# A change to a kernel

A Trainium2 kernel in Tile. Each change is traced through the code before it is run; then its result is given, and at the end why.

## The inputs

From the reference program:

~~~python
D_MODEL = 1024
BATCH = 1
SEQ = 2048
DEPTH = 2
CTX_LEN = 256
GRID_W = 64
Q_BLOCK = 128
ROPE_THETA = 10000.0
EPS = 1e-6
A_HEAD_DIM = 128
A_HEADS = D_MODEL // (2 * A_HEAD_DIM)
A_KV_HEADS = A_HEADS // 2
A_WIDTH = A_HEADS * A_HEAD_DIM
A_KV_WIDTH = A_KV_HEADS * A_HEAD_DIM
B_HEAD_DIM = 64
B_HEADS = D_MODEL // (4 * B_HEAD_DIM)
B_QK_WIDTH = B_HEADS * 2 * B_HEAD_DIM
B_WIDTH = B_HEADS * 2 * B_HEAD_DIM
ATTN_WIDTH = A_WIDTH + B_WIDTH
KV_COLS = 2 * A_KV_WIDTH + B_QK_WIDTH + B_WIDTH
ATTN_IN_COLS = KV_COLS + A_WIDTH + B_QK_WIDTH + ATTN_WIDTH
F_GROUPS = 4
F_WIDTH = D_MODEL
F_GROUP_DIM = F_WIDTH // F_GROUPS
N_ATTN_LAYERS = (DEPTH + 1) // 2
N_FOURIER_LAYERS = DEPTH // 2
kernel_name = "hybrid_gqa_diffattn_fourier_dit"
_drawn_inputs = setup_inputs
def setup_inputs(seed: int = 0) -> dict:
    key = jax.random.key(seed)
    ks = jax.random.split(key, 24)
    nrm = lambda k, shape: jax.random.normal(k, shape, dtype=jnp.float32)
    D = D_MODEL
    return {
        "x": nrm(ks[0], (BATCH, SEQ, D)),
        "c": nrm(ks[1], (BATCH, D)),
        "ctx": nrm(ks[2], (BATCH, CTX_LEN, D)),
        "c_ctx": nrm(ks[3], (D,)),
        "ada_w": nrm(ks[4], (DEPTH, D, 3 * D)) * (0.5 * D ** -0.5),
        "ada_b": nrm(ks[5], (DEPTH, 3 * D)) * 0.01,
        "norm_g": 1.0 + 0.02 * nrm(ks[6], (DEPTH, D)),
        "attn_in_w": nrm(ks[7], (N_ATTN_LAYERS, D, ATTN_IN_COLS)) * D ** -0.5,
        "attn_qn_g": 1.0 + 0.02 * nrm(ks[8], (N_ATTN_LAYERS, A_HEAD_DIM)),
        "attn_kn_g": 1.0 + 0.02 * nrm(ks[9], (N_ATTN_LAYERS, A_HEAD_DIM)),
        "lam_q1": 0.1 * nrm(ks[10], (N_ATTN_LAYERS, B_HEAD_DIM)),
        "lam_k1": 0.1 * nrm(ks[11], (N_ATTN_LAYERS, B_HEAD_DIM)),
        "lam_q2": 0.1 * nrm(ks[12], (N_ATTN_LAYERS, B_HEAD_DIM)),
        "lam_k2": 0.1 * nrm(ks[13], (N_ATTN_LAYERS, B_HEAD_DIM)),
        "attn_subln_g": 1.0 + 0.02 * nrm(ks[14], (N_ATTN_LAYERS, 2 * B_HEAD_DIM)),
        "attn_out_w": nrm(ks[15], (N_ATTN_LAYERS, ATTN_WIDTH, D)) * ATTN_WIDTH ** -0.5,
        "fourier_in_w": nrm(ks[16], (N_FOURIER_LAYERS, D, 2 * F_WIDTH)) * D ** -0.5,
        "fourier_out_w": nrm(ks[17], (N_FOURIER_LAYERS, F_WIDTH, D)) * F_WIDTH ** -0.5,
        "final_g": 1.0 + 0.02 * nrm(ks[18], (D,)),
    }
def setup_inputs(seed=0):
    import zlib
    import numpy as np
    out = dict(_drawn_inputs(seed))
    spreads = {}
    factors = {'ctx': 4.33,
     'c_ctx': 2.81,
     'ada_b': 6.892,
     'norm_g': 8.0,
     'attn_qn_g': 8.0,
     'attn_kn_g': 8.0,
     'lam_q1': 64.0,
     'lam_k1': 4.906,
     'lam_q2': 64.0,
     'lam_k2': 43.656,
     'attn_subln_g': 31.72,
     'final_g': 8.408}
    for name, (base, spread) in spreads.items():
        noise = np.random.default_rng([zlib.crc32(name.encode()), seed]).standard_normal(out[name].shape)
        drawn = base * np.exp(spread * noise) if base else spread * noise
        out[name] = __import__('jax').numpy.asarray(drawn.astype(out[name].dtype))
    for name, factor in factors.items():
        out[name] = (out[name] * factor).astype(out[name].dtype)
    return out
~~~

## The kernel

This version passes the check below. Parts that the changes do not touch are left out, as marked.

~~~python
import math
from contextlib import ExitStack
import numpy as np
import concourse.bass as bass
import concourse.tile as tile
from concourse import mybir
from concourse.masks import make_identity
from concourse._compat import with_exitstack
F32 = mybir.dt.float32
F32R = mybir.dt.float32r
AF = mybir.ActivationFunctionType
ALU = mybir.AluOpType
AX = mybir.AxisListType
PSUM = bass.MemoryType.PSUM
DRAM = bass.MemoryType.DRAM
P = 128
D = 1024
KT = D // P
N = 2048
C = 256
L = N + C
NT = N // P
LT = L // P
G = 512
NG = N // G
EPS = 1e-6
LAM0 = 0.8 - 0.6 * math.exp(-0.3 * 0)
# ... lines 28 to 37 stand in the diff
        nc.scalar.copy(hi, src)
    elif hi_eng is nc.gpsimd:
        nc.gpsimd.tensor_scalar(out=hi, in0=src, scalar1=1.0, scalar2=1.0, op0=ALU.mult, op1=ALU.mult)
    else:
        (hi_eng or nc.vector).tensor_copy(hi, src)
    (lo_eng or nc.vector).tensor_tensor(out=lo, in0=src, in1=hi.bitcast(F32), op=ALU.subtract)
def mm3(nc, out, lh, ll, rh, rl, start, stop):
    nc.tensor.matmul(out, lh, rh, start=start, stop=False)
    nc.tensor.matmul(out, lh, rl, start=False, stop=False)
    nc.tensor.matmul(out, ll, rh, start=False, stop=stop)
P2PAIRS = 8
P2HEADS = 4
P2K = 13
P2T = 6
P2TAIL = {"Z5'": ("*0",), "H6'": ("*1",), "L5'": ("+0",), "H8'": ("*2",), "L8'": ("+1",), "L9'": ("+2",)}
P2SEG = ((0, 512), (512, 512), (1024, 512), (1536, 512), (2048, 256))
P2ORDER = """
    S00 H2' S01 E52' L2' T3' E53' M00 S02 F1'' M01 E54' S03 M02 H3' S04 M03 T4' P0' M04 H4' X5' C0 L3' P1'
    E00 L4' T5' E01 X4' S10 Y5' Z5' E02 S11 M10 E03 S12 M11 Q'' E04 S13 M12 H5' S14 M13 T6' P2' M14 H6' C1
    L5' P3' E10 L6' T7' E11 S20 H7' T8' M20 E12 S21 L7' P4' H8' M21 E13 S22 T9' L8' E14 S23 H9' M22 O'' M23
# ... lines 58 to 62 left out
""".split()
# ... lines 64 to 66 left out
def block_kernel(ctx: ExitStack, tc: tile.TileContext, a):
    nc = tc.nc
    V, S, T, Q = nc.vector, nc.scalar, nc.tensor, nc.gpsimd
    ld = nc.sync.dma_start
    st = nc.scalar.dma_start
    const = ctx.enter_context(tc.tile_pool(name="const", bufs=1))
    small = ctx.enter_context(tc.tile_pool(name="small", bufs=4))
    dram = ctx.enter_context(tc.tile_pool(name="dram", bufs=1, space=DRAM))
    def dt_(name, shape):
        return dram.tile(shape, F32, name=name, tag=name)
    kA_d = dt_("kA", [P, 2, L])
    kB_d = dt_("kB", [P, 4, 2, L])
    qA_d = dt_("qA", [P, 4, N])
    qB_d = dt_("qB", [P, 4, N])
    vA_d = dt_("vA", [P, 2, LT, P])
    vB_d = dt_("vB", [P, 4, LT, P])
    g1_d = [dt_(f"g1{i}", [P, N]) for i in range(8)]
    o_d = [dt_(f"o{i}", [P, N]) for i in range(8)]
    g2_d = [dt_(f"g2{i}", [P, N]) for i in range(8)]
# ... lines 86 to 91 stand in the diff
    make_identity(nc, ident)
    ones = const.tile([P, P], F32, name="ones")
    V.memset(ones, 1.0)
    epst = const.tile([P, 1], F32, name="epst")
    V.memset(epst, EPS)
    adab = const.tile([P, 2, 24], F32, name="adab")
    ld(adab, a["adab"])
    ngc = const.tile([P, 2, KT], F32, name="ngc")
    ld(ngc, a["ngc"])
    qng = const.tile([P, P], F32, name="qng")
    ld(qng, a["qn_g"].partition_broadcast(P))
    kng = const.tile([P, P], F32, name="kng")
    ld(kng, a["kn_g"].partition_broadcast(P))
    subc = const.tile([P, 1], F32, name="subc")
    ld(subc, a["subln"])
    lams = const.tile([P, 2], F32, name="lams")
    with tc.tile_pool(name="lamb", bufs=1, reuse_waits="tile", side="right") as lamb:
        lamv = lamb.tile([P, 256], F32, name="lamv")
        ld(lamv, a["lamv"].partition_broadcast(P))
        lamp = lamb.tile([P, 128], F32, name="lamp")
        V.tensor_tensor(out=lamp, in0=lamv[:, 0:128], in1=lamv[:, 128:256], op=ALU.mult)
        V.tensor_reduce(out=lams, in_=lamp.rearrange("p (a b) -> p a b", a=2), axis=AX.X, op=ALU.add)
    lame = const.tile([P, 2], F32, name="lame")
    S.activation(lame, lams, AF.Exp)
    nlam = const.tile([P, 1], F32, name="nlam")
    V.tensor_tensor(out=nlam, in0=lame[:, 1:2], in1=lame[:, 0:1], op=ALU.subtract)
    V.tensor_scalar(out=nlam, in0=nlam, scalar1=-LAM0, scalar2=None, op0=ALU.add)
    lam0 = const.tile([P, 1], F32, name="lam0")
    V.tensor_scalar(out=lam0, in0=nlam, scalar1=0.0, scalar2=None, op0=ALU.mult)
    V.tensor_scalar(out=nlam, in0=nlam, scalar1=LAM_MAX, scalar2=-LAM_MAX, op0=ALU.min, op1=ALU.max)
    V.tensor_tensor(out=nlam, in0=nlam, in1=lam0, op=ALU.add)
    V.tensor_scalar(out=qng, in0=qng, scalar1=P ** -0.5, scalar2=None, op0=ALU.mult)
    subs = const.tile([P, 1], F32, name="subs")
    V.tensor_scalar(out=subs, in0=subc, scalar1=(1.0 - LAM0), scalar2=None, op0=ALU.mult)
# ... lines 126 to 132 left out
        V.tensor_tensor(out=m, in0=col[:, 0:16, 0], in1=col[:, 0:16, 1], op=ALU.add)
        V.tensor_tensor(out=shift[:, i, :], in0=m[:, 0:8], in1=adab[:, l, 0:8], op=ALU.add)
        V.tensor_tensor(out=gs[:, i, :], in0=m[:, 8:16], in1=adab[:, l, 8:16], op=ALU.add)
        V.scalar_tensor_tensor(out=gs[:, i, :], in0=gs[:, i, :], scalar=1.0, in1=ngc[:, l, :],
                               op0=ALU.add, op1=ALU.mult)
# ... lines 138 to 141 left out
        V.scalar_tensor_tensor(out=junk, in0=aw, scalar=1.0, in1=cb[:, h * 512:(h + 1) * 512],
                               op0=ALU.mult, op1=ALU.mult, accum_out=out)
    def rstd(ss, n, inv):
        m = small.tile([P, n], F32, name="rm", tag=f"rm{n}")
        V.tensor_scalar(out=m, in0=ss, scalar1=inv, scalar2=EPS, op0=ALU.mult, op1=ALU.add)
# ... lines 147 to 149 left out
        V.reciprocal(out=r, in_=y)
        t = small.tile([P, n], F32, name="rt", tag=f"rt{n}")
        V.tensor_tensor(out=t, in0=r, in1=r, op=ALU.mult)
        V.tensor_tensor(out=t, in0=t, in1=m, op=ALU.mult)
        V.tensor_scalar(out=t, in0=t, scalar1=-0.5, scalar2=1.5, op0=ALU.mult, op1=ALU.add)
        r2 = small.tile([P, n], F32, name="rr2", tag=f"rs{n}")
        V.tensor_tensor(out=r2, in0=r, in1=t, op=ALU.mult)
# ... lines 157 to 159 left out
        S.activation(junk, x, AF.Square, accum_out=ss)
        r = rstd(ss, 1, 1.0 / D)
        V.tensor_scalar(out=out, in0=x, scalar1=r, scalar2=None, op0=ALU.mult)
    def startup(pool, grp, pp, cb):
        rc = pool.tile([P, 2, 257], F32, name="rc")
# ... lines 165 to 199 left out
    with ExitStack() as ph:
        pp = ph.enter_context(tc.tile_pool(name="p1ps", bufs=4, reuse_waits="tile", space=PSUM))
        lnp = ph.enter_context(tc.tile_pool(name="p1ln", bufs=2, reuse_waits="tile", side="right"))
        grp = ph.enter_context(tc.tile_pool(name="p1g", bufs=3, reuse_waits="tile"))
        cb = lnp.tile([P, D], F32, name="cb", tag="cb", bufs=1)
        ld(cb, a["cc"][0].partition_broadcast(P))
        S.activation(cb, cb, AF.Silu)
        wp = ph.enter_context(tc.tile_pool(name="p1w", bufs=2, reuse_waits="tile"))
        with tc.tile_pool(name="p0", bufs=1, reuse_waits="tile", side="right") as p0:
            startup(p0, grp, pp, cb)
        vvp = ph.enter_context(tc.tile_pool(name="p1v", bufs=3, reuse_waits="tile"))
        wk = ph.enter_context(tc.tile_pool(name="p1k", bufs=2, reuse_waits="tile", side="right"))
        def load_group(src, tiles, mi):
            hi = grp.tile([P, KT, G], F32R, name="ghi", tag="ghi")
            lo = grp.tile([P, KT, G], F32R, name="glo", tag="glo")
            for i, t in enumerate(tiles):
# ... lines 216 to 219 left out
                for b in range(2):
                    tr = pp.tile([P, 4, P], F32, name="tr", tag="tr", bufs=3)
# ... lines 222 to 224 left out
                    for k in range(4):
                        kt = 4 * b + k
                        S.activation(h[:, k, :], tr[:, k, :], AF.Identity,
                                     bias=shift[:, mi, kt:kt + 1], scale=gs[:, mi, kt:kt + 1])
                    sl = (slice(None), slice(4 * b, 4 * b + 4), slice(i * P, (i + 1) * P))
                    split(nc, hi[sl], lo[sl], h)
            return hi, lo
        def load_w(col):
            ph_, pl_ = [], []
            for q in range(4):
                raw = wp.tile([P, 2, 512], F32, name="wraw", tag="wraw", bufs=2)
                ld(raw, a["w_in"][q * 2 * P:(q + 1) * 2 * P, col:col + 512].rearrange("(k p) c -> p k c", p=P))
                hi = wp.tile([P, 2, 512], F32R, name="whi", tag="whi", bufs=5)
                lo = wp.tile([P, 2, 512], F32R, name="wlo", tag="wlo", bufs=5)
# ... lines 239 to 242 left out
        def load_rope(t, kind):
            w, src = (256, a["ropeA"]) if kind in ("kva", "qa") else (128, a["ropeB"])
# ... lines 245 to 274 left out
        def put_T(src, dsts, t, stack=False):
            nh = 2 if dsts is kA_d else 4
            tr = pp.tile([P, 4, P], F32, name="tr", tag="tr", bufs=3)
            for h in range(nh):
                T.transpose(tr[:, h, :], src[:, h * P:(h + 1) * P], ident)
            if stack:
                hi = wk.tile([P, 4, P], F32R, name="kTh", tag="qT", bufs=2)
                lo = wk.tile([P, 4, P], F32R, name="kTl", tag="qT", bufs=2)
# ... lines 283 to 322 left out
            tr = pp.tile([P, 4, P], F32, name="tr", tag="tr", bufs=3)
# ... lines 324 to 337 left out
        for half in range(2):
# ... lines 339 to 351 left out
                            ps = pp.tile([P, 512], F32, name="mm", tag="mm", bufs=5)
# ... lines 353 to 356 left out
                            o = vvp.tile([P, 512], F32, name="sg", tag="vv")
# ... lines 358 to 364 left out
                        ps = pp.tile([P, 512], F32, name="mm", tag="mm", bufs=5)
# ... lines 366 to 376 left out
        def steps(self, pool):
            view = lambda t: t.rearrange("p (h g t) -> p g h t", h=4, g=NG)[:, self.g0:self.g1]
            flat = lambda t: t.rearrange("p (g h t) -> p g h t", h=4, t=4)
            w, lim, msk, m, r = [pool.tile([P, self.n], F32, name=nm, tag=nm, bufs=1)
                                 for nm in ("fw", "flim", "fmsk", "fm", "fr")]
            self.r = r
            yield V.tensor_scalar(out=flat(w), in0=view(s1all), scalar1=OSCALE, scalar2=None, op0=ALU.mult)
            yield V.tensor_scalar(out=flat(m), in0=view(ssall), scalar1=1.0 / P, scalar2=None, op0=ALU.mult)
            yield V.tensor_tensor(out=w, in0=w, in1=w, op=ALU.mult)
            yield V.tensor_scalar(out=lim, in0=w, scalar1=F32_MAX, scalar2=None, op0=ALU.mult)
            yield V.scalar_tensor_tensor(out=m, in0=w, scalar=EPS, in1=m, op0=ALU.mult, op1=ALU.add)
            yield S.activation(r, m, AF.Sqrt)
            yield V.tensor_tensor(out=flat(msk), in0=view(ssall), in1=flat(lim), op=ALU.is_le)
            yield V.reciprocal(out=r, in_=r)
            for _ in range(2):
                yield V.tensor_tensor(out=w, in0=r, in1=r, op=ALU.mult)
                yield V.tensor_tensor(out=w, in0=w, in1=m, op=ALU.mult)
                yield V.tensor_scalar(out=w, in0=w, scalar1=-0.5, scalar2=1.5, op0=ALU.mult, op1=ALU.add)
                yield V.tensor_tensor(out=r, in0=r, in1=w, op=ALU.mult)
            yield V.scalar_tensor_tensor(out=r, in0=r, scalar=OSCALE, in1=msk, op0=ALU.mult, op1=ALU.mult)
        def put(self, pool, ps):
            T.transpose(ps[0:self.n, 0:P], self.r, ident)
            rows = pool.tile([self.n, P], F32, name="frow", tag="frow", bufs=1)
            V.tensor_copy(rows, ps[0:self.n, 0:P])
            self.r = None
            for g in range(self.g0, self.g1):
                ld(s1_d[g], rows[(g - self.g0) * 16:(g - self.g0 + 1) * 16, :])
    with ExitStack() as ph:
        pp = ph.enter_context(tc.tile_pool(name="p2ps", bufs=1, reuse_waits="tile", space=PSUM))
        qp = ph.enter_context(tc.tile_pool(name="p2q", bufs=2, reuse_waits="tile", side="right"))
        kp = ph.enter_context(tc.tile_pool(name="p2k", bufs=P2K, reuse_waits="tile", side="right"))
        ep = ph.enter_context(tc.tile_pool(name="p2e", bufs=7, reuse_waits="tile"))
        tp = ph.enter_context(tc.tile_pool(name="p2t", bufs=P2T, reuse_waits="tile"))
        vp = ph.enter_context(tc.tile_pool(name="p2v", bufs=14, reuse_waits="tile"))
        KP = L // 3
        QT = 256
        SEG = P2SEG
        CH = [(0, 512), (512, 256), (768, 256), (1024, 512), (1536, 512), (2048, 256)]
        def load_split(pool, src, name, eng=(None, None)):
            hs, ls = [], []
            for i in range(3):
                lo = pool.tile([P, KP], F32R, name=name + "l", tag="kv")
                ld(lo.bitcast(F32), src[:, i * KP:(i + 1) * KP])
                hi = pool.tile([P, KP], F32R, name=name + "h", tag="kv")
# ... lines 421 to 439 left out
        class Task:
            def __init__(self, n, terms, pair, prev):
                self.n, self.terms, self.pair, self.prev, self.segs = n, terms, pair, prev, []
            def S(self, i):
# ... lines 444 to 459 left out
            def C(self):
                self.nm = small.tile([P, 1], F32, name="nm", tag="nm")
                V.tensor_reduce(out=self.nm, in_=self.m3, axis=AX.X, op=ALU.max, negate=True)
            def E(self, i):
# ... lines 464 to 477 left out
            def Y(self):
                self.rs = small.tile([P, 1], F32, name="rs", tag="rs")
# ... lines 480 to 489 left out
            def tail(self, op, i):
                sg = slice(int(i) * KP, (int(i) + 1) * KP)
# ... lines 492 to 495 left out
            def scale(self, eng, by, onto=None):
                for i in range(3):
                    sg = slice(i * KP, (i + 1) * KP)
# ... lines 499 to 502 left out
        class Pair:
# ... lines 504 to 509 left out
            def Q(self):
                self.sq = tp.tile([P, 256], F32, name="sq", tag="sq", bufs=2)
                S.activation(self.sq, self.o, AF.Square, scale=OSCALE)
            def O(self, ms):
# ... lines 514 to 518 left out
        class Item:
            def __init__(self, pair, j):
                self.p, self.j = pair, j
            def T(self):
                self.tr = pp.tile([P, 2, 2, P], F32, name="ptr", tag="ptr", bufs=2)
                for k in range(2):
                    for i in range(2):
                        kt = 2 * self.j + k
                        T.transpose(self.tr[:, k, i, :], self.p.es[i][:, kt * P:(kt + 1) * P], ident)
            def H(self):
                self.th = tp.tile([P, 2, 256], F32R, name="th", tag="th")
                S.copy(self.th, self.tr.rearrange("p k i q -> p k (i q)"))
            def L(self):
                self.tl = tp.tile([P, 2, 256], F32R, name="tl", tag="tl")
                V.tensor_tensor(out=self.tl, in0=self.tr.rearrange("p k i q -> p k (i q)"),
                                in1=self.th.bitcast(F32), op=ALU.subtract)
            def P(self):
# ... lines 536 to 539 left out
                for k in range(2):
                    kt = 2 * self.j + k
# ... lines 542 to 558 left out
        steps = [(h, pr) for h in range(P2HEADS) for pr in range(P2PAIRS)]
# ... lines 560 to 563 left out
        def begin(n):
# ... lines 565 to 571 left out
            pa = Pair(hd.get("vA"), o_d[h], pr * QT, None)
            pb = Pair(hd.get("vB"), o_d[4 + h], pr * QT, h * NT + 2 * pr)
# ... lines 574 to 580 left out
        with tc.manual_schedule(engines=P2MANUAL):
            for n in range(len(steps) + 2):
                for word in P2ORDER:
# ... lines 584 to 597 left out
                    elif op == "O":
                        sums.append(pairs[2 * step + 1])
                        if n >= len(steps):
                            sums.pop().O(pp.tile([P, 512], F32, name="ms", tag="ptr", bufs=2))
                    else:
                        getattr(pairs[2 * step + 1], op)()
                    if word == "S20" and n == 0:
                        load_values(0)
                        pairs[0].v, pairs[1].v = hd["vA"], hd["vB"]
                    if n == len(steps):
                        for part in P2TAIL.get(word, ()):
                            tasks[-1].tail(*part)
                        if op == "L" and step == n - 1:
                            next(rest, None)
                            if not next(rest, None) and early.r is not None:
# ... lines 613 to 620 stand in the diff
            cs = slice(c * 512, (c + 1) * 512)
            for kt in order:
                raw = pool.tile([P, 512], F32, name="wr", tag="wr", bufs=4)
                ld(raw, src[kt * P:(kt + 1) * P, cs])
                if l:
                    Q.tensor_tensor(out=raw, in0=raw, in1=gate[:, cs], op=ALU.mult)
                h = pools[c].tile([P, 512], F32R, name=f"w{l}h{kt}{c}", tag=f"h{kt}{c}", bufs=1)
                lo = pools[c].tile([P, 512], F32R, name=f"w{l}l{kt}{c}", tag=f"l{kt}{c}", bufs=1)
                split(nc, h, lo, raw, S, lo_eng[c])
                res[c].append((h, lo))
        return res, None if l else gate
    def out_proj(pp, lp, us, wg, x, add):
        w, gate = wg
        for c in range(2):
            cs = slice(c * 512, (c + 1) * 512)
            for i in range(4):
                ps = pp.tile([P, 512], F32, name="mm", tag="mm", bufs=5)
                ts_ = slice(i * P, (i + 1) * P)
                for k in range(KT):
                    mm3(nc, ps, us[k][0][:, ts_], us[k][1][:, ts_], *w[c][k], k == 0, k == KT - 1)
                if gate is not None:
                    t = lp.tile([P, 512], F32, name="gx", tag="gx", bufs=2)
                    V.tensor_tensor(out=t, in0=ps, in1=gate[:, cs], op=ALU.mult)
                    ps = t
                add.tensor_tensor(out=x[i][:, cs], in0=ps, in1=x[i][:, cs], op=ALU.add)
                if c == 1:
                    yield i
# ... lines 648 to 659 stand in the diff
            for b in range(2):
                tr = pp.tile([P, 4, P], F32, name="tr", tag="tr", bufs=3)
                for k in range(4):
                    T.transpose(tr[:, k, :], xn[:, (4 * b + k) * P:(4 * b + k + 1) * P], ident)
                h = lp.tile([P, 4, P], F32, name="h2", tag="h2")
                for k in range(4):
                    kt = 4 * b + k
                    S.activation(h[:, k, :], tr[:, k, :], AF.Identity,
                                 bias=shift[:, 2, kt:kt + 1], scale=gs[:, 2, kt:kt + 1])
                st(h2_d[:, 4 * b:4 * b + 4, t * P:(t + 1) * P], h)
        for g in TOKEN_GROUPS:
            cs = slice(g * G, (g + 1) * G)
            us = []
            for b in range(KT):
                o = op.tile([P, G], F32, name="ol", tag="ol")
# ... lines 675 to 685 stand in the diff
                    V.tensor_tensor(out=u, in0=u, in1=rc, op=ALU.mult)
                h = up.tile([P, G], F32R, name="uh", tag="uh")
                l = up.tile([P, G], F32R, name="ul", tag="ul")
                split(nc, h, l, u, S)
# ... lines 690 to 698 stand in the diff
                ld(x, a["x"][(4 * g + i) * P:(4 * g + i + 1) * P, :])
                xs.append(x)
            for i in out_proj(pp, lp, us, wres, xs, Q):
                st(x1_d[4 * g + i], xs[i])
                second_mod(xs[i], 4 * g + i)
# ... lines 704 to 739 stand in the diff
                        if half == 0 and op is ALU.add:
                            Q.tensor_copy(h34[:, kt:kt + 1], b_[:, 0:1])
# ... lines 742 to 748 stand in the diff
                ph_, pl_ = [], []
                for q in range(4):
                    raw = wp.tile([P, 2, CW], F32, name="wraw", tag="wraw", bufs=2)[:, :, 0:w]
                    for k in range(2):
                        kt = 2 * q + k
                        if ci < 2:
                            ld(raw[:, k, :], wur_d[kt][:, ci * CW:ci * CW + w])
                        else:
                            ld(raw[:, k, :], a["wg2"][kt * P:(kt + 1) * P, (ci - 2) * 512:(ci - 1) * 512])
                    hi = wp.tile([P, 2, CW], F32R, name="whi", tag="whi", bufs=5)[:, :, 0:w]
                    lo = wp.tile([P, 2, CW], F32R, name="wlo", tag="wlo", bufs=5)[:, :, 0:w]
                    split(nc, hi, lo, raw, Q)
                    ph_ += [hi[:, 0, :], hi[:, 1, :]]
                    pl_ += [lo[:, 0, :], lo[:, 1, :]]
                return ph_, pl_
            def quarter(row, dst, n, w, blocks):
                tr = pp.tile([P, 512], F32, name="qtr", tag="qtr", bufs=2)
                for i, (c, cw) in enumerate(blocks):
                    T.matmul(tr[0:cw, i:i + 1], row[0:1, c:c + cw], ones[0:1, 0:1], start=True, stop=True)
                V.tensor_copy(dst, tr[0:n, 0:w])
# ... lines 769 to 775 stand in the diff
                        ps = pp.tile([P, 512], F32, name="mm", tag="mm", bufs=5)
                        cs = slice(c, c + w)
# ... lines 778 to 795 stand in the diff
                        ps = pp.tile([P, 512], F32, name="mm", tag="mm", bufs=5)
                        for kt in range(KT):
                            mm3(nc, ps[0:1, 0:w], h4h[:, kt:kt + 1], h4l[:, kt:kt + 1],
                                whi[kt][:, c:c + w], wlo[kt][:, c:c + w], kt == 0, kt == KT - 1)
                        V.tensor_copy(row[:, c:c + w], ps[0:1, 0:w])
# ... lines 801 to 830 stand in the diff
        FM4 = fp.tile([P, 4], F32, name="FM4")
# ... lines 832 to 906 stand in the diff
            cs = slice(g * G, (g + 1) * G)
            side = (0, 1, 1, 0)[g]
            us = []
            gy = lp.tile([4, G], F32, name="gy", tag="gy")
            for b in range(4):
                ld(gy[b:b + 1, :], g2_d[4 + b][0:1, cs])
            uy = lp.tile([4, G], F32, name="uy", tag="uy")
            V.tensor_tensor(out=uy, in0=Y[:, side, :], in1=gy, op=ALU.mult)
            if g >= 2:
                V.tensor_tensor(out=uy[:, 0:1], in0=Y4, in1=gy[:, 0:1], op=ALU.mult)
# ... lines 917 to 923 stand in the diff
                if g >= 2:
                    V.tensor_tensor(out=u[:, 0:1], in0=f4[:, b % 4:b % 4 + 1], in1=gt[:, 0:1], op=ALU.mult)
                if b >= 4:
                    ld(u[0:1, :], uy[b - 4:b - 3, :])
                h = up.tile([P, G], F32R, name="uh", tag="uh")
                l = up.tile([P, G], F32R, name="ul", tag="ul")
                split(nc, h, l, u, S)
                us.append((h, l))
            xs = []
            for i in range(4):
                x = xp.tile([P, D], F32, name="xr", tag="xr")
                ld(x, x1_d[4 * g + i])
                xs.append(x)
            for i in out_proj(pp, lp, us, wres, xs, V):
                y = lp.tile([P, D], F32, name="y", tag="y", bufs=2)
                ss = small.tile([P, 1], F32, name="ss", tag="ss")
                S.activation(y, xs[i], AF.Square, accum_out=ss)
# ... lines 941 to 948 stand in the diff
def _rope_tables():
    pos = _perm()
    rows, cols = (pos // 64).astype(np.float32), (pos % 64).astype(np.float32)
    out = []
    for dim in (128, 64):
        q = dim // 4
        inv = (np.float32(10000.0) ** (-np.arange(q, dtype=np.float32) / np.float32(q))).astype(np.float32)
        ang = np.stack([rows[:, None] * inv, cols[:, None] * inv], 1).astype(np.float32)
        c, s = np.cos(ang).astype(np.float32), np.sin(ang).astype(np.float32)
        out.append(np.stack([c, c], 2).reshape(N, dim))
        out.append(np.stack([-s, s], 2).reshape(N, dim))
    return np.ascontiguousarray(np.concatenate(out, 1))
def _round12(x):
# ... lines 962 to 971 stand in the diff
    for nm, t in (("c", np.cos(ang)), ("s", np.sin(ang))):
        t[(k % (N // 2) == 0) if nm == "s" else (k % (N // 2) == N // 4)] = 0.0
        t = t / math.sqrt(N)
        h = _round12(t)
        out["dft_" + nm + "h"] = h.astype(np.float32)
        out["dft_" + nm + "l"] = (t - h).astype(np.float32)
    c = _dft_cols() % 4
    out["alt"] = (np.array([1.0, 1.0, -1.0, -1.0])[c] / math.sqrt(N)).astype(np.float32)
    return out
def _rmat():
    d = np.arange(256)[:, None]
    k = np.arange(128)[None, :]
    ang = 2.0 * np.pi * ((d * k) % 256) / 256
    c, s = np.cos(ang) / 16.0, np.sin(ang) / 16.0
    s[:, 0] = 0.0
    middle = np.where(d % 2 == 0, 1.0, -1.0) / 16.0
    return np.concatenate([c, middle, s], 1).astype(np.float32)
def _frow_perm():
    first = [g * 256 + k for g in range(4) for k in range(128)]
    second = [g * 256 + (128 if k == 0 else 256 - k) for g in range(4) for k in range(128)]
    return np.array(first + second)
def _layout(i):
    i = {k: np.asarray(v) for k, v in i.items()}
# ... lines 995 to 1033 left out
~~~

## The check

Each version is built for the chip and then run in the instruction-level simulator with its race detector on. The run must end, and the outputs must be finite and agree with the reference within bounds. A version can fail by a data race, a semaphore race, a deadlock, NaN or inf, wrong values, a read of memory that it has not written, or a refusal by the build. The simulator fills memory that was never written with NaN and refuses most reads of bytes that still belong to an earlier tile. Tile gives a tile its slot at its first write; tiles of one tag take their slots in the order in which the code first writes them, while other ready work may be reordered; a deadlock over slots is found when the kernel is built.

## Change 1, to the kernel above

~~~diff
--- before.py
+++ after.py
@@ -28,10 +28,11 @@
 OSCALE = 2.0 ** -36
 LAM_MAX = 1e23
 F32_MAX = 3.4028235e38
-DFT_CH = [(0, 258, 0), (258, 256, 0), (514, 512, 1)]
-NDFT = 1026
+DFT_CH = [(0, 258), (258, 256)]
+NDFT = 514
 CW = 516
 TOKEN_GROUPS = (0, 3, 1, 2)
+SETS = {"G0": "ab", "G3": "ca", "E0": "bc", "O0": "ac", "G1": "ba", "O1": "cb", "E1": "ac", "G2": "ba"}
 COL_KVA, COL_KB, COL_VB, COL_QA, COL_QB, COL_G = 0, 512, 1024, 1536, 2048, 2560
 def split(nc, hi, lo, src, hi_eng=None, lo_eng=None):
     if hi_eng is nc.scalar:
@@ -86,6 +87,7 @@
     h2_d = dt_("h2", [P, KT, N])
     x1_d = [dt_(f"x1{i}", [P, D]) for i in range(NT)]
     wur_d = [dt_(f"wur{i}", [P, CW + 512]) for i in range(8)]
+    eo_d = [dt_(f"eo{ci}", [4, P, CW]) for ci in range(2)]
     s1_d = [dt_(f"s1r{g}", [4 * NG, P]) for g in range(NG)]
     gate_d = dt_("gates", [2 * KT, P])
     ident = const.tile([P, P], F32, name="ident")
@@ -613,8 +615,8 @@
                                 early.put(tp, pp.tile([P, 512], F32, name="ftr", tag="s4"))
                     if word == "S30" and n + 1 < len(steps):
                         qs.append(load_qs(*steps[n + 1]))
-    def load_wres(pool, pools, src, l, order, lo_eng):
-        gate = pool.tile([P, D], F32, name=f"gate{l}", tag="gate", bufs=1)
+    def load_wres(pool, gpool, pools, src, l, order, lo_eng):
+        gate = gpool.tile([P, D], F32, name=f"gate{l}", tag="gate", bufs=1)
         ld(gate, gate_d[l * KT:(l + 1) * KT, :].rearrange("k p -> (k p)").partition_broadcast(P))
         res = [[], []]
         for c in range(2):
@@ -648,12 +650,13 @@
     with ExitStack() as ph:
         pp = ph.enter_context(tc.tile_pool(name="p3ps", bufs=2, reuse_waits="tile", space=PSUM))
         up = ph.enter_context(tc.tile_pool(name="p3u", bufs=10, reuse_waits="tile"))
-        lp = ph.enter_context(tc.tile_pool(name="p3l", bufs=2, reuse_waits="tile"))
         w1p = ph.enter_context(tc.tile_pool(name="p3w1", bufs=1, reuse_waits="tile"))
         xp = ph.enter_context(tc.tile_pool(name="p3x", bufs=5, reuse_waits="tile"))
+        lp = ph.enter_context(tc.tile_pool(name="p3l", bufs=2, reuse_waits="tile"))
         wp = ph.enter_context(tc.tile_pool(name="p3w", bufs=1, reuse_waits="tile", side="right"))
         op = ph.enter_context(tc.tile_pool(name="p3o", bufs=4, reuse_waits="tile", side="right"))
-        wres = load_wres(wp, (wp, w1p), a["w_out"], 0, range(KT), (Q, Q))
+        fp = ph.enter_context(tc.tile_pool(name="p3f", bufs=2, reuse_waits="tile", side="right"))
+        wres = load_wres(wp, lp, (wp, w1p), a["w_out"], 0, range(KT), (Q, Q))
         def second_mod(x, t):
             xn = lp.tile([P, D], F32, name="xn2", tag="xn2")
             ln_rows(x, xn, xn)
@@ -675,11 +678,11 @@
                 ld(o, o_d[b][:, cs])
                 gt = op.tile([P, G], F32, name="gl", tag="gl")
                 ld(gt, g1_d[b][:, cs])
-                u = lp.tile([P, G], F32, name="u", tag="u", bufs=3)
+                u = fp.tile([P, G], F32, name="u", tag="u", bufs=3)
                 if b < 4:
                     V.tensor_tensor(out=u, in0=o, in1=gt, op=ALU.mult)
                 else:
-                    rc = lp.tile([P, G], F32, name="rcp", tag="rcp")
+                    rc = fp.tile([P, G], F32, name="rcp", tag="rcp")
                     ld(rc, s1_d[g][(b - 4) * 4:(b - 3) * 4, :]
                        .rearrange("t q -> (t q)").partition_broadcast(P))
                     V.scalar_tensor_tensor(out=u, in0=o, scalar=subs, in1=gt, op0=ALU.mult, op1=ALU.mult)
@@ -690,9 +693,9 @@
                 us.append((h, l))
             if g == TOKEN_GROUPS[0]:
                 late = Factors(1, NG)
-                for _ in late.steps(lp):
+                for _ in late.steps(fp):
                     pass
-                late.put(lp, pp.tile([P, 4, P], F32, name="ftr", tag="tr", bufs=3)[:, 0, :])
+                late.put(fp, pp.tile([P, 4, P], F32, name="ftr", tag="tr", bufs=3)[:, 0, :])
             xs = []
             for i in range(4):
                 x = xp.tile([P, D], F32, name="xr", tag="xr")
@@ -704,36 +707,47 @@
     with ExitStack() as ph:
         dp = ph.enter_context(ExitStack())
         sp = dp.enter_context(tc.tile_pool(name="eo", bufs=1, reuse_waits="tile"))
-        EH, EL = [sp.tile([P, 4, CW], F32R, name=nm) for nm in ("EH", "EL")]
-        OH, OL = [sp.tile([P, 4, 512], F32R, name=nm) for nm in ("OH", "OL")]
-        E1 = sp.tile([P, 4, CW], F32, name="E1")
-        O1 = sp.tile([P, 4, 512], F32, name="O1")
+        (EH, EL, E1H, E1L), (OH, OL, O1H, O1L) = [
+            [sp.tile([P, 4, w], F32R, name=nm + p) for p in ("H", "L", "1H", "1L")] for nm, w in (("E", CW), ("O", 512))]
         E4 = sp.tile([P, 5], F32, name="E4")
         O4 = sp.tile([P, 4], F32, name="O4")
+        tb = dp.enter_context(tc.tile_pool(name="tab0", bufs=1, reuse_waits="tile"))
+        alt = tb.tile([P, NDFT], F32, name="alt")
+        def load_tables(pool, r):
+            c0, w = DFT_CH[r]
+            out = []
+            for nm in ("ch", "cl", "sh", "sl"):
+                t = pool.tile([P, 4, w], F32R, name=f"{nm}{r}")
+                Q.dma_start(out=t, in_=a["dft_" + nm][:, c0:c0 + w].rearrange("(j p) n -> p j n", p=P))
+                out.append(t)
+            return out
         with ExitStack() as pb:
             pp = pb.enter_context(tc.tile_pool(name="p4ps", bufs=4, reuse_waits="tile", space=PSUM))
             wp = pb.enter_context(tc.tile_pool(name="p4w", bufs=2, reuse_waits="tile", side="right"))
-            hp = pb.enter_context(tc.tile_pool(name="p4g", bufs=1, reuse_waits="tile", side="right"))
-            wk = pb.enter_context(tc.tile_pool(name="p4k", bufs=3, reuse_waits="tile"))
+            rp = pb.enter_context(tc.tile_pool(name="p4r", bufs=4, reuse_waits="tile", side="right"))
+            hp = pb.enter_context(tc.tile_pool(name="p4g", bufs=4, reuse_waits="tile", side="right"))
+            cp = pb.enter_context(tc.tile_pool(name="p4c", bufs=4, reuse_waits="tile"))
+            wk = pb.enter_context(tc.tile_pool(name="p4k", bufs=2, reuse_waits="tile"))
             zp = pb.enter_context(tc.tile_pool(name="p4z", bufs=1, reuse_waits="tile"))
             h34 = zp.tile([P, KT], F32, name="h34")
             h4 = zp.tile([P, KT], F32, name="h4")
             h4h, h4l = [zp.tile([P, KT], F32R, name=nm) for nm in ("h4h", "h4l")]
-            def operand(src):
-                t = hp.tile([P, 2, G], F32R, name="hl", tag="hl", bufs=20)
+            def operand(src, kt, key):
+                b = SETS[key][kt // 4]
+                t = (cp if b == "c" else hp).tile([P, 2, G], F32R, name="hl" + b, tag="hl" + b)
                 split(nc, t[:, 0, :], t[:, 1, :], src, S)
                 return t[:, 0, :], t[:, 1, :]
             def load_raw(g, kt):
-                raw = wk.tile([P, G], F32, name="hraw", tag="hraw", bufs=4)
+                raw = rp.tile([P, G], F32, name="hraw", tag="hraw")
                 ld(raw, h2_d[:, kt, g * G:(g + 1) * G])
                 return raw
-            def load_h2(g):
-                return [operand(load_raw(g, kt)) for kt in range(KT)]
-            def load_fold(half, op):
+            def load_h2(g, key):
+                return [operand(load_raw(g, kt), kt, key) for kt in range(KT)]
+            def load_fold(half, op, key):
                 out = []
                 for kt in range(KT):
                     a_, b_ = [load_raw(g, kt) for g in TOKEN_GROUPS[2 * half:2 * half + 2]]
-                    e = wk.tile([P, G], F32, name="hf", tag="hf", bufs=2)
+                    e = wk.tile([P, G], F32, name="hf", tag="hf")
                     V.tensor_tensor(out=e, in0=a_, in1=b_, op=op)
                     if op is ALU.add or half == 0:
                         Q.tensor_copy(e[:, 0:1], a_[:, 0:1])
@@ -742,7 +756,7 @@
                     else:
                         Q.tensor_tensor(out=e[:, 0:1], in0=b_[:, 0:1], in1=h34[:, kt:kt + 1], op=ALU.subtract)
                         Q.tensor_tensor(out=h4[:, kt:kt + 1], in0=b_[:, 0:1], in1=h34[:, kt:kt + 1], op=ALU.add)
-                    out.append(operand(e))
+                    out.append(operand(e, kt, key))
                 return out
             def load_w4(ci):
                 w = CW if ci == 0 else 512
@@ -769,7 +783,7 @@
             def project(ci, half, hs):
                 whi, wlo = load_w4(ci)
                 cols = ((0, 258), (258, 258)) if ci == 0 else ((0, 512),)
-                one, hi_, lo_ = ((E1, EH, EL), (O1, OH, OL))[ci]
+                hi_, lo_, hi1, lo1 = ((EH, EL, E1H, E1L), (OH, OL, O1H, O1L))[ci]
                 for j in range(4):
                     ms = slice(j * P, (j + 1) * P)
                     for c, w in cols:
@@ -778,18 +792,22 @@
                         for kt in range(KT):
                             mm3(nc, ps[:, 0:w], hs[kt][0][:, ms], hs[kt][1][:, ms], whi[kt][:, cs], wlo[kt][:, cs],
                                 kt == 0, kt == KT - 1)
-                        e1 = one[:, j, cs]
                         if half == 0:
-                            S.copy(e1, ps[:, 0:w])
+                            o = wk.tile([P, 512], F32, name="sg", tag="sg")[:, 0:w]
+                            S.copy(o, ps[:, 0:w])
+                            st(eo_d[ci][j, :, cs], o)
                             continue
                         if ci == 1 and j == 0:
                             row = zp.tile([1, CW + 4], F32, name="row", tag="row")[:, 0:512]
                             V.tensor_copy(row, ps[0:1, :])
                             quarter(row, O4, P, 4, [(g * P, P) for g in range(4)])
-                        e = wk.tile([P, 512], F32, name="e", tag="ee", bufs=2)[:, 0:w]
+                        e1 = rp.tile([P, G], F32, name="eo", tag="hraw")[:, 0:w]
+                        ld(e1, eo_d[ci][j, :, cs])
+                        e = wk.tile([P, 512], F32, name="e", tag="hf")[:, 0:w]
                         V.tensor_tensor(out=e, in0=e1, in1=ps[:, 0:w], op=(ALU.add, ALU.subtract)[ci])
                         V.tensor_tensor(out=e1, in0=e1, in1=ps[:, 0:w], op=(ALU.subtract, ALU.add)[ci])
                         split(nc, hi_[:, j, cs], lo_[:, j, cs], e, S)
+                        split(nc, hi1[:, j, cs], lo1[:, j, cs], e1, S, Q)
                 if half == 1 and ci == 0:
                     row = zp.tile([1, CW + 4], F32, name="row", tag="row")
                     for c, w in cols:
@@ -801,30 +819,30 @@
                     V.tensor_copy(row[:, CW:CW + 4], row[:, 128:CW:129])
                     quarter(row, E4[:, 0:4], P, 4, [(g * 129, P) for g in range(4)])
                     quarter(row, E4[0:4, 4:5], 4, 1, [(CW, 4)])
-            def gates(half):
-                groups = TOKEN_GROUPS[2 * half:2 * half + 2]
-                gh = {}
+            def gates(g, key):
+                hs = load_h2(g, key)
                 for ci in (2, 3):
                     whi, wlo = load_w4(ci)
-                    for g in groups:
-                        if g not in gh:
-                            gh[g] = load_h2(g)
-                        for i in range(4):
-                            ps = pp.tile([P, 512], F32, name="mm", tag="mm", bufs=5)
-                            ms = slice(i * P, (i + 1) * P)
-                            for kt in range(KT):
-                                mm3(nc, ps, whi[kt][:, ms], wlo[kt][:, ms], *gh[g][kt], kt == 0, kt == KT - 1)
-                            o = wk.tile([P, 512], F32, name="sg", tag="sg")
-                            S.activation(o, ps, AF.Silu)
-                            st(g2_d[(ci - 2) * 4 + i][:, g * G:(g + 1) * G], o)
-            gates(0)
-            project(0, 0, load_fold(0, ALU.add))
-            project(1, 0, load_fold(0, ALU.subtract))
-            odd_ = load_fold(1, ALU.subtract)
+                    for i in range(4):
+                        ps = pp.tile([P, 512], F32, name="mm", tag="mm", bufs=5)
+                        ms = slice(i * P, (i + 1) * P)
+                        for kt in range(KT):
+                            mm3(nc, ps, whi[kt][:, ms], wlo[kt][:, ms], *hs[kt], kt == 0, kt == KT - 1)
+                        o = wk.tile([P, 512], F32, name="sg", tag="sg")
+                        S.activation(o, ps, AF.Silu)
+                        st(g2_d[(ci - 2) * 4 + i][:, g * G:(g + 1) * G], o)
+            gates(TOKEN_GROUPS[0], "G0")
+            gates(TOKEN_GROUPS[1], "G3")
+            project(0, 0, load_fold(0, ALU.add, "E0"))
+            project(1, 0, load_fold(0, ALU.subtract, "O0"))
+            gates(TOKEN_GROUPS[2], "G1")
+            ld(alt, a["alt"].partition_broadcast(P))
+            tabs = [load_tables(tb, 0)]
+            odd_ = load_fold(1, ALU.subtract, "O1")
             split(nc, h4h, h4l, h4)
             project(1, 1, odd_)
-            project(0, 1, load_fold(1, ALU.add))
-            gates(1)
+            project(0, 1, load_fold(1, ALU.add, "E1"))
+            gates(TOKEN_GROUPS[3], "G2")
         fp = ph.enter_context(tc.tile_pool(name="fo", bufs=1, reuse_waits="tile", side="right"))
         FM = fp.tile([P, 4, 2, 512], F32, name="FM")
         FL = fp.tile([P, 4, 2, 512], F32, name="FL")
@@ -832,75 +850,73 @@
         FL4 = fp.tile([P, 4], F32, name="FL4")
         Y = fp.tile([4, 2, 512], F32, name="Y")
         Y4 = fp.tile([4, 1], F32, name="Y4")
+        wp = ph.enter_context(tc.tile_pool(name="p6w", bufs=1, reuse_waits="tile", side="right"))
+        gp = ph.enter_context(tc.tile_pool(name="p6g", bufs=3, reuse_waits="tile", side="right"))
         with ExitStack() as pd:
             pp = pd.enter_context(tc.tile_pool(name="p5ps", bufs=2, reuse_waits="tile", space=PSUM))
-            wk = pd.enter_context(tc.tile_pool(name="p5k", bufs=3, reuse_waits="tile", side="right"))
-            tb = pd.enter_context(tc.tile_pool(name="p5t", bufs=1, reuse_waits="tile", side="right"))
-            tl = pd.enter_context(tc.tile_pool(name="p5l", bufs=1, reuse_waits="tile"))
-            alt = wk.tile([P, NDFT], F32, name="alt", tag="alt", bufs=1)
-            odd = [[tl.tile([P, 4, w], F32R, name=f"{nm}{r}") for r in "HL"] for nm, w in (("e", CW), ("o", 512))]
-            tabs = {}
-            for ci in range(3):
-                c0, w, r = DFT_CH[ci]
-                tabs[ci] = [(tl if r else tb).tile([P, 4, w], F32R, name=f"{nm}{ci}")
-                            for nm in ("ch", "cl", "sh", "sl")]
-            ld(alt, a["alt"].partition_broadcast(P))
-            for ci in range(3):
-                c0, w, r = DFT_CH[ci]
-                for nm, t in zip(("ch", "cl", "sh", "sl"), tabs[ci]):
-                    Q.dma_start(out=t, in_=a["dft_" + nm][:, c0:c0 + w].rearrange("(j p) n -> p j n", p=P))
-            for ci, (c0, w, r) in enumerate(DFT_CH):
-                ch, cl, sh, sl = tabs[ci]
-                if ci == 1:
-                    for (hi, lo), e in zip(odd, (E1, O1)):
-                        for j in range(4):
-                            split(nc, hi[:, j, :], lo[:, j, :], e[:, j, :], S)
-                (eh, el), (oh, ol) = odd if r else ((EH, EL), (OH, OL))
-                ny = slice(128, CW, 129)
-                pn = pp.tile([P, 512], F32, name="pn", tag="pn")
-                for j in range(4):
-                    mm3(nc, pn[0:4, 0:w], eh[:, j, ny], el[:, j, ny], ch[:, j, :], cl[:, j, :], j == 0, j == 3)
-                if r == 0:
-                    yv = wk.tile([4, 512], F32, name="yv", tag="yv", bufs=1)
-                    V.scalar_tensor_tensor(out=yv[:, 0:w], in0=alt[0:4, c0:c0 + w], scalar=E4[0:4, 4:5],
-                                           in1=pn[0:4, 0:w], op0=ALU.mult, op1=ALU.add)
-                    V.tensor_copy(Y[:, ci, 0:512:2], yv[:, 0:256])
-                    if ci == 0:
-                        V.tensor_copy(Y4, yv[:, 256:257])
-                else:
-                    V.tensor_copy(Y[:, :, 1:512:2], pn[0:4, :].rearrange("p (a b) -> p a b", a=2))
-                def put(dst, dst4, in0, in1, op):
-                    if ci < 2:
-                        V.tensor_tensor(out=dst[:, ci, 0:512:2], in0=in0[:, 0:256], in1=in1[:, 0:256], op=op)
-                        if ci == 0:
-                            V.tensor_tensor(out=dst4, in0=in0[:, 256:257], in1=in1[:, 256:257], op=op)
-                    else:
-                        V.tensor_tensor(out=dst[:, :, 1:512:2], in0=in0.rearrange("p (a b) -> p a b", a=2),
-                                        in1=in1.rearrange("p (a b) -> p a b", a=2), op=op)
+            tb1 = pd.enter_context(tc.tile_pool(name="tab1", bufs=1, reuse_waits="tile"))
+            tabs.append(load_tables(tb1, 1))
+            wk = pd.enter_context(tc.tile_pool(name="p5k", bufs=1, reuse_waits="tile"))
+            ny = slice(128, CW, 129)
+            for r, (c0, w) in enumerate(DFT_CH):
+                ch, cl, sh, sl = tabs[r]
+                eh, el, oh, ol = ((EH, EL, OH, OL), (E1H, E1L, O1H, O1L))[r]
+                rs, al = slice(r * 256, r * 256 + 256), alt[:, c0:c0 + w]
+                def part(ps, hi, lo, csl, th, tl_, odd, n):
+                    for j in (2 * odd, 2 * odd + 1):
+                        mm3(nc, ps, hi[:, j, csl], lo[:, j, csl], th[:, j, 0:n], tl_[:, j, 0:n], j % 2 == 0, j % 2 == 1)
+                def tile_(nm, p=P, bufs=1):
+                    return wk.tile([p, 258], F32, name=nm, tag=nm, bufs=bufs)
                 for g in range(4):
                     gsl, csl = slice(g * P, (g + 1) * P), slice(g * 129, g * 129 + P)
-                    pa = pp.tile([P, 512], F32, name="pa", tag="pa", bufs=3)
-                    pb_ = pp.tile([P, 512], F32, name="pb", tag="pb", bufs=3)
-                    for j in range(4):
-                        mm3(nc, pa[:, 0:w], eh[:, j, csl], el[:, j, csl], ch[:, j, :], cl[:, j, :], j == 0, j == 3)
-                    for j in range(4):
-                        mm3(nc, pb_[:, 0:w], oh[:, j, gsl], ol[:, j, gsl], sh[:, j, :], sl[:, j, :], j == 0, j == 3)
-                    A = wk.tile([P, 512], F32, name="A", tag="A")
-                    V.scalar_tensor_tensor(out=A[:, 0:w], in0=alt[:, c0:c0 + w], scalar=(E4, O4)[r][:, g:g + 1],
-                                           in1=(pa, pb_)[r][:, 0:w], op0=ALU.mult, op1=ALU.add)
-                    x, y = (A, pb_) if r == 0 else (pa, A)
-                    put(FM[:, g], FM4[:, g:g + 1], x[:, 0:w], y[:, 0:w], ALU.subtract)
-                    put(FL[:, g], FL4[:, g:g + 1], x[:, 0:w], y[:, 0:w], ALU.add)
+                    ae = pp.tile([P, 512], F32, name="ae", tag="ae")[:, 0:w]
+                    bo = pp.tile([P, 512], F32, name="bo", tag="bo")[:, 0:w]
+                    m = pp.tile([P, 2, 256], F32, name="m", tag="m")
+                    part(ae, eh, el, csl, ch, cl, 0, w)
+                    part(bo, oh, ol, gsl, sh, sl, 1, w)
+                    part(m[:, 0, :], eh, el, csl, ch, cl, 1, 256)
+                    part(m[:, 1, :], oh, ol, gsl, sh, sl, 0, 256)
+                    x, y = tile_("x", bufs=2)[:, 0:w], tile_("y", bufs=2)[:, 0:256]
+                    if r == 0:
+                        V.scalar_tensor_tensor(out=x, in0=al, scalar=E4[:, g:g + 1], in1=ae, op0=ALU.mult, op1=ALU.add)
+                        S.copy(y, m[:, 1, :])
+                        ce, so = x, bo
+                    else:
+                        S.copy(x, bo)
+                        V.scalar_tensor_tensor(out=y, in0=al, scalar=O4[:, g:g + 1], in1=m[:, 1, :],
+                                               op0=ALU.mult, op1=ALU.add)
+                        ce, so = ae, x
+                    g1, g2, g3, g4 = [tile_(f"g{i}") for i in range(4)]
+                    V.tensor_tensor(out=g1[:, 0:w], in0=ce, in1=so, op=ALU.subtract)
+                    V.tensor_tensor(out=g2[:, 0:256], in0=m[:, 0, :], in1=y, op=ALU.subtract)
+                    V.tensor_tensor(out=g3[:, 0:w], in0=ce, in1=so, op=ALU.add)
+                    V.tensor_tensor(out=g4[:, 0:256], in0=m[:, 0, :], in1=y, op=ALU.add)
+                    for k, op in enumerate((ALU.add, ALU.subtract)):
+                        V.tensor_tensor(out=FM[:, g, k, rs], in0=g1[:, 0:256], in1=g2[:, 0:256], op=op)
+                        Q.tensor_tensor(out=FL[:, g, k, rs], in0=g3[:, 0:256], in1=g4[:, 0:256], op=op)
+                    if r == 0:
+                        Q.tensor_copy(FM4[:, g:g + 1], g1[:, 256:257])
+                        Q.tensor_copy(FL4[:, g:g + 1], g3[:, 256:257])
+                pe = pp.tile([P, 512], F32, name="pn", tag="pn")[0:4, 0:w]
+                po = pp.tile([P, 512], F32, name="pn", tag="pn")[0:4, 0:256]
+                part(pe, eh, el, ny, ch, cl, 0, w)
+                part(po, eh, el, ny, ch, cl, 1, 256)
+                yv = tile_("yv", 4)[:, 0:w]
+                if r == 0:
+                    V.scalar_tensor_tensor(out=yv, in0=al[0:4], scalar=E4[0:4, 4:5], in1=pe, op0=ALU.mult, op1=ALU.add)
+                    V.tensor_copy(Y4, yv[:, 256:257])
+                else:
+                    V.tensor_copy(yv, pe)
+                for k, op in enumerate((ALU.add, ALU.subtract)):
+                    V.tensor_tensor(out=Y[:, k, rs], in0=yv[:, 0:256], in1=po, op=op)
         dp.close()
         pp = ph.enter_context(tc.tile_pool(name="p6ps", bufs=2, reuse_waits="tile", space=PSUM))
-        wp = ph.enter_context(tc.tile_pool(name="p6w", bufs=1, reuse_waits="tile"))
+        up = ph.enter_context(tc.tile_pool(name="p6u", bufs=10, reuse_waits="tile"))
         w1p = ph.enter_context(tc.tile_pool(name="p6w1", bufs=1, reuse_waits="tile"))
-        up = ph.enter_context(tc.tile_pool(name="p6u", bufs=10, reuse_waits="tile"))
-        gp = ph.enter_context(tc.tile_pool(name="p6g", bufs=4, reuse_waits="tile"))
         xp = ph.enter_context(tc.tile_pool(name="p6x", bufs=4, reuse_waits="tile"))
         lp = ph.enter_context(tc.tile_pool(name="p6l", bufs=1, reuse_waits="tile"))
         KORDER = (0, 4, 1, 5, 2, 6, 3, 7)
-        wres = load_wres(wp, (wp, w1p), a["w_fout"], 1, KORDER, (Q, V))
+        wres = load_wres(wp, wp, (wp, w1p), a["w_fout"], 1, KORDER, (Q, V))
         fing = lp.tile([P, D], F32, name="fing", tag="fing")
         ld(fing, a["final_g"].partition_broadcast(P))
         for g in range(NG):
@@ -917,7 +933,7 @@
             for b in KORDER:
                 gt = gp.tile([P, G], F32, name="gl", tag="gl")
                 ld(gt, g2_d[b][:, cs])
-                u = lp.tile([P, G], F32, name="u", tag="u", bufs=3)
+                u = gp.tile([P, G], F32, name="u", tag="u", bufs=3)
                 f = (FM, FL)[(b // 4 + g // 2) % 2]
                 f4 = (FM4, FL4)[(b // 4 + g // 3) % 2]
                 V.tensor_tensor(out=u, in0=f[:, b % 4, side, :], in1=gt, op=ALU.mult)
@@ -941,8 +957,10 @@
                 r = rstd(ss, 1, 1.0 / D)
                 V.scalar_tensor_tensor(out=y, in0=xs[i], scalar=r, in1=fing, op0=ALU.mult, op1=ALU.mult)
                 st(a["out"][(4 * g + i) * P:(4 * g + i + 1) * P, :], y)
+def _parity():
+    return np.concatenate([np.arange(0, N // 4, 2), np.arange(1, N // 4, 2)])
 def _perm():
-    n = np.arange(N // 4)
+    n = _parity()
     p = np.concatenate([n, N // 2 - n, N // 2 + n, N - n])
     p[N // 2], p[3 * N // 4] = N // 4, 3 * N // 4
     return p
@@ -962,10 +980,9 @@
     m, e = np.frexp(x)
     return np.ldexp(np.round(m * 4096.0) / 4096.0, e)
 def _dft_cols():
-    e, o = np.arange(0, N // 4, 2), np.arange(1, N // 4, 2)
-    return np.concatenate([e, [N // 4, N // 4], N // 2 - e, o, N // 2 - o])
+    return np.insert(_parity(), 256, [N // 4, N // 4])
 def _dft_tables():
-    m = np.arange(N // 4)[:, None]
+    m = _parity()[:, None]
     k = (m * _dft_cols()[None, :]) % N
     ang = 2.0 * np.pi * k / N
     out = {}
~~~

### Trace

1. The hunks, in order.
 - Constants: `DFT_CH` shrinks to two channels, `NDFT` goes from 1026 to 514, and `SETS` is new.
 - DRAM: two tiles `eo_d`, [4, P, CW].
 - `load_wres` takes a separate pool for the gate. Phase 3 moves `gate` to `lp`, and `u`, `rcp` and the `late` factors to a new right-side pool `p3f`.
 - Phase 4: `E1H..O1L` replace `E1`, `O1`. `tab0` is opened early. Operands rotate over tags `hla`, `hlb`, `hlc`, 4 slots each. Raw tiles move to `rp`. Half-0 projections spill to `eo_d`. `gates` runs per group.
 - Phase 5: DFT by row parity, PSUM tags `ae`, `bo`, `m`, `pn`.
 - Phase 6: pools reordered, `u` in `gp`.
 - Host: `_parity`, `_perm`, `_dft_cols`, `_dft_tables`.

2. Host indices. `_parity()` gives 0,2,..,510 and then 1,3,..,511. In `_perm`, n=0 is still at index 0, so `p[N // 2], p[3 * N // 4]` still replaces the duplicate N/2 and the out-of-range N with 512 and 1536. Every token appears once. `np.insert(_parity(), 256, [512, 512])` has length 514: 256 evens, 512 twice, 256 odds. Channels (0,258) and (258,256) cover it, and `alt` also has 514 entries.

3. Is the DFT algebra right? Rows j=0,1 are even m and j=2,3 are odd m. For output N/2-k, cos(πm-θ) is cosθ for even m and -cosθ for odd m; sin(πm-θ) is -sinθ for even m and sinθ for odd m. In the code `ae` is cosine over even m, `m[:,0]` cosine over odd, `bo` sine over odd, and `m[:,1]` sine over even. At k, A-B = (ae-bo)+(m0-m1) = g1+g2. At N/2-k it is (ae-m0)-(bo-m1) = g1-g2. For A+B, g3+g4 and g3-g4 follow equally. The four stores agree.

4. The N/4 token. For even k its factor is cos(πk/2), the same at 1024-k, so it belongs beside `ae`; the line `in0=al, scalar=E4[...], in1=ae` puts it there. For odd k the factor sin(πk/2) changes sign at 1024-k, so it belongs with even-m sine, `m[:, 1, :]`; the r=1 line puts it there. The `alt` values 1,1,-1,-1 for c%4 match both.

5. Column 256 (k=512): cos is 0 for odd m and sin is 0 for even m, so `g1[:,256]` and `g3[:,256]` are complete, and `Y4` from `yv[:, 256:257]` is too. `_dft_tables` zeroes the exact zeros by its mask. For Y, pe+po and pe-po are k and N/2-k. The stores `[.., k, rs]` with rs 0:256 and 256:512 match parity token order, which phase 6 reads as `f[:, b % 4, side, :]`.

6. Even/odd k sets. For half 1, `project` forms `e` as E0+E1 for ci=0 and O0-O1 for ci=1, which serve even k; the other signs go to `e1`. Phase 5 takes `(EH, EL, OH, OL)` for r=0 and `(E1H, E1L, O1H, O1L)` for r=1. The tuple order in `project`, `hi_, lo_, hi1, lo1`, matches the order of creation H, L, 1H, 1L.

7. The spill. Half 0 writes `st(eo_d[ci][j, :, cs], o)`; half 1 reads the same j and cs. For ci=0 the pieces are 0:258 and 258:516 within CW; for ci=1, 0:512. Columns 512:516 of `eo_d[1]` are neither written nor read. The store is on the ACT queue and the load on SP. The Trainium skill's DMA page gives such DMAs no order without the completion semaphore. `eo_d` comes from the `dram` tile pool, so the tracked write-then-read dependence supplies that wait.

8. Operand slots. Each half of a key is 4 tiles. First trips: G0 takes a,b; G3 takes c, then a after G0; E0 takes b, then c after G3. O0 takes a after G3 and c after E0. G1 takes b after E0 and a after O0. O1 takes c after O0 and b after G1. E1 takes a after G1 and c after O1's projection; `load_fold(1, ALU.add, "E1")` is evaluated after `project(1, 1, odd_)`. G2 takes b,a. Every wait points to work written earlier, so no cycle. `odd_` holds c and b only through that projection.

9. Could sharing `hraw` and `hf` cycle? For O1, all 16 raws are first written before `project(1, 1)` uses `hraw` for `e1`. Each `e1` waits for raws whose folds were written earlier; E1's raws follow the last `e1`. The `e` tiles in `hf` (2 slots) are consumed by the next `split`. Apart from each fold's pair `a_`, `b_`, which fits the 4 slots of `hraw`, no later tile of the same tag is needed to free an earlier one.

10. Engine legality. `split(..., e1, S, Q)` copies on ScalarE and subtracts on GpSimd, all SBUF. The skill's PSUM page allows one PSUM tensor input per VectorE instruction. r=0: g1 reads x (SBUF) and bo; g2 reads m and y (SBUF). r=1: `ce` is ae in PSUM, `so` is x in SBUF. Y reads yv and po. GpSimd's FL adds read g3, g4 in SBUF. All obey it.

11. PSUM. `ae`, `bo`, `m`, `pn` at 2 slots make exactly 8 banks; 258 columns fit one bank. `m` holds two groups in one bank. The second `start` clears has_written bits but leaves data; the first group already ended at `j % 2 == 1`, six matmuls in all. Could the second group slip between them? Both are on TensorE, which completes matmuls in program order, and Tile gives two TensorE instructions on one bank of one tile queue order, as written. The operands are settled well ahead: O is projected before E, and both before G2's matmuls. The m1 matmuls therefore stay behind m0's, whichever are ready first. Each `start` pairs with its own `stop` for both odd=0 (j 0,1) and odd=1 (j 2,3).

12. Space in phase 4, bytes per partition.
 - `eo`: 4×8256 + 4×8192 + 64 = 65856. `tab0`: 2080 + 4×4128 = 18592.
 - `p4c` 16384, `p4k` 8192, `p4z` about 2208, `p4w` 2×4128 + 10×4128 = 49536, `p4r` 8192, `p4g` 32768.
 - The sum is 201728. The old set was about 205.6 thousand, so this phase shrinks against a version that fitted.
 
 Phase 5: 65856 + 18592 + 16384 + 9504 + 36960 + 45056 + 12288 = 204640, below the old phase-4 figure. Phase 6 is at most about 204.9 thousand. Phase 3 is near 184 thousand.

13. Pool nesting. `pb` closes before `fo`, `p6w`, `p6g` open on the right; `tab1` and `p5k` are on the left above `tab0` and leave with `pd` before `dp.close()`. Last in, first out holds on each side. `tab0` tables load during phase 4 and are first read in phase 5; `tab1` is loaded on entry to `pd`. The table tiles give distinct names and no tag, as `EH`, `EL` and the old tables did from a comprehension. Here the target is a plain `t`; if the variable name rather than `name=` set the tag, four live tiles would share one slot. An explicit name being the tag is the natural reading, yet the code does not settle it.

14. Reads before writes. x, y, g1 to g4 are written to 256 or w before being read; column 256 is read only at r=0, where w=258. `yv` 256 is read only at r=0. All four `E1*`/`O1*` tiles are filled over all j and columns. `gate` is loaded before `out_proj`.

15. Left out: `_layout` and the shapes it declares; consistency with `_perm` rests there. The riskiest new access is the `eo_d` reload, closed by the tile dependence of step 7; next is the shared `m` bank, closed by the finished first group. No fault follows from the printed lines, so the forecast is that the version passes.

Verdict before the run: it passes the check (chance of passing: 85 in 100).

### Result

The version passed the check. It also gave the right result on a Trainium2 chip.

## Why change 1 passed

A near version was refused by the build:

~~~text
ValueError: Not enough space for pool "p5k" with 9.28125 kb per partition, max_allocated=0 in MemoryType.SB. There was 8.6875 kb per partition left
  Pool allocated at kernel.py:855
  line 1042, in kernel: block_kernel(tc, aps)
~~~

From that version to this one (the hunks that bear on the fault; 4 others are left out):

~~~diff
--- before.py
+++ after.py
@@ -848,5 +852,5 @@
         Y4 = fp.tile([4, 1], F32, name="Y4")
         wp = ph.enter_context(tc.tile_pool(name="p6w", bufs=1, reuse_waits="tile", side="right"))
-        gp = ph.enter_context(tc.tile_pool(name="p6g", bufs=4, reuse_waits="tile", side="right"))
+        gp = ph.enter_context(tc.tile_pool(name="p6g", bufs=3, reuse_waits="tile", side="right"))
         with ExitStack() as pd:
             pp = pd.enter_context(tc.tile_pool(name="p5ps", bufs=2, reuse_waits="tile", space=PSUM))
~~~

Of the phases that step 12 counts, the tightest is phase 5, in SBUF, while `p5k` is open. `eo`, `tab0`, `tab1`, `fo`, `p6w` and `p6g` are all live then, because the last two are opened before the phase that uses them.

The message gives the near version 8.6875 kb, or 8896 bytes, left at `p5k`. The pool asks for 9.28125 kb, or 9504 bytes: nine 258-column tiles of 1032 bytes, 1056 each once padded. It was 608 bytes short.

The line that keeps it right is `gp = ph.enter_context(tc.tile_pool(name="p6g", bufs=3, ...))`. With `bufs=4` the tag `gl` has four 2048-byte slots and `u` three, 14336 bytes; with three it is 12288. The 2048 bytes freed leave 1440 after `p5k`. The 4 other hunks are not printed; the diff lists them as not bearing on the fault. In the passing code `eo_d` is in DRAM, and the tiles for `hf`, `sg` and `hraw` belong to pools that close with `pb`, so none of them enters this sum.

The rule, that every open pool must fit in what is left of the partition, comes from the message; the sizes come from the code.

The spill through `eo_d` holds because it is a pool tile, so Tile orders the load after the store.

The trace in hindsight. The forecast was right. Step 12 decided it: its 204640 bytes for phase 5 recounts exactly, with `p5k` at 9504 and `p6g` at 12288, and lies under the 205600 of the old phase 4, which fitted. The message puts the room at 206080, so the margin is 1440. Step 15 ranked the `eo_d` reload as the riskiest access, while the near version broke on space. Step 13 rested on a guess about names as tags; the pass settles it for this build. The order in step 11, of two groups sharing a bank of `m`, did no harm: both are in one tile, so Tile keeps them as written. Step 15 left `_layout` open, and the right values settle that for these inputs.

To carry over. When a change opens a later phase's pools early, add up in bytes, with padding, every pool live at the tightest point, and compare the total with one known to fit.
